# A change to a kernel

A Trainium2 kernel in raw Bass. Each change is traced through the code before it is run; then its result is given, and at the end why.

## The inputs

From the reference program:

~~~python
D_MODEL = 2048
BATCH = 1
SEQ = 256
DEPTH = 2
N_MIXERS = 2
N_RET_LAYERS = (DEPTH + 1) // 2
N_NSA_LAYERS = DEPTH // 2
EPS = 1e-6
NEG_INF = -1e30
FORCE_SCORE = 1e4
RET_HEADS = 8
RET_DK = D_MODEL // RET_HEADS
RET_DV = 2 * RET_DK
RET_QK_W = RET_HEADS * RET_DK
RET_V_W = RET_HEADS * RET_DV
RET_IN = 2 * RET_QK_W + 2 * RET_V_W
RET_CHUNK = 128
NSA_HEADS = 16
NSA_GROUPS = 4
NSA_REP = NSA_HEADS // NSA_GROUPS
NSA_DH = D_MODEL // NSA_HEADS
NSA_WIDTH = NSA_HEADS * NSA_DH
NSA_KV = NSA_GROUPS * NSA_DH
NSA_BRANCHES = 3
NSA_IN = NSA_WIDTH + 6 * NSA_KV + NSA_HEADS * NSA_BRANCHES + NSA_WIDTH
CMP_LEN = 32
CMP_STRIDE = 16
SLC_BLOCK = 64
TOP_N = 16
WINDOW = 512
Q_BLOCK = 128
kernel_name = "interleaved_retention_nsa_gated_hybrid"
_drawn_inputs = setup_inputs
def setup_inputs(seed: int = 0) -> dict:
    key = jax.random.key(seed)
    ks = jax.random.split(key, 14)
    nrm = lambda k, shape, scale: jax.random.normal(k, shape, jnp.float32) * scale
    return {
        "x": nrm(ks[0], (BATCH, SEQ, D_MODEL), 1.0),
        "norm_g": 1.0 + nrm(ks[1], (DEPTH, D_MODEL), 0.01),
        "ret_w_in": nrm(ks[2], (N_RET_LAYERS, D_MODEL, RET_IN), D_MODEL ** -0.5),
        "ret_w_out": nrm(ks[3], (N_RET_LAYERS, RET_V_W, D_MODEL), RET_V_W ** -0.5),
        "nsa_w_in": nrm(ks[4], (N_NSA_LAYERS, D_MODEL, NSA_IN), D_MODEL ** -0.5),
        "nsa_cmp_pos_k": nrm(ks[5], (N_NSA_LAYERS, CMP_LEN, NSA_DH), 0.1),
        "nsa_cmp_w1_k": nrm(ks[6], (N_NSA_LAYERS, CMP_LEN * NSA_DH, NSA_DH), (CMP_LEN * NSA_DH) ** -0.5),
        "nsa_cmp_w2_k": nrm(ks[7], (N_NSA_LAYERS, NSA_DH, NSA_DH), NSA_DH ** -0.5),
        "nsa_cmp_pos_v": nrm(ks[8], (N_NSA_LAYERS, CMP_LEN, NSA_DH), 0.1),
        "nsa_cmp_w1_v": nrm(ks[9], (N_NSA_LAYERS, CMP_LEN * NSA_DH, NSA_DH), (CMP_LEN * NSA_DH) ** -0.5),
        "nsa_cmp_w2_v": nrm(ks[10], (N_NSA_LAYERS, NSA_DH, NSA_DH), NSA_DH ** -0.5),
        "nsa_w_out": nrm(ks[11], (N_NSA_LAYERS, NSA_WIDTH, D_MODEL), NSA_WIDTH ** -0.5),
        "final_g": 1.0 + nrm(ks[12], (D_MODEL,), 0.01),
    }
def setup_inputs(seed=0):
    import zlib
    import numpy as np
    out = dict(_drawn_inputs(seed))
    spreads = {}
    factors = {'norm_g': 4.853, 'nsa_cmp_pos_k': 8.0, 'nsa_cmp_pos_v': 3.87, 'final_g': 5.806}
    for name, (base, spread) in spreads.items():
        noise = np.random.default_rng([zlib.crc32(name.encode()), seed]).standard_normal(out[name].shape)
        drawn = base * np.exp(spread * noise) if base else spread * noise
        out[name] = __import__('jax').numpy.asarray(drawn.astype(out[name].dtype))
    for name, factor in factors.items():
        out[name] = (out[name] * factor).astype(out[name].dtype)
    return out
~~~

## The kernel

This version passes the check below. Parts that the changes do not touch are left out, as marked.

~~~python
from contextlib import ExitStack
import concourse.bass as bass
from concourse import mybir
F32 = mybir.dt.float32
F32R = mybir.dt.float32r
ACT = mybir.ActivationFunctionType
ALU = mybir.AluOpType
AX = mybir.AxisListType
P = 128
EPS = 1e-6
COLS = 512
KPC = 4
RING = 4
BRANCHES = 3
CMP_LEN, CMP_STRIDE = 32, 16
RET_HEADS = 8
NSA_HEADS = 16
def known(n, value):
    return type(n) is int and n == value
def trunk(nc, x, norm_g, ret_w_in, ret_w_out, nsa_w_in, cmp_pos_k, cmp_w1_k, cmp_w2_k, cmp_pos_v,
          cmp_w1_v, cmp_w2_v, nsa_w_out, final_g, identity, decay, neg_slopes, distance,
          cmp_seen, out):
    _, S, D = x.shape
    TT = S // P
    KT = D // P
    H = RET_HEADS
    DK = D // H
    G = NSA_HEADS // 4
    R = NSA_HEADS // G
    DH = D // NSA_HEADS
    KV = G * DH
    NC = (S - CMP_LEN) // CMP_STRIDE + 1
# ... lines 33 to 35 left out
    CG = D // COLS
# ... lines 37 to 46 left out
    with ExitStack() as ctx:
        def sb(name, shape, dt=F32):
            return ctx.enter_context(nc.sbuf_tensor(name, shape, dt))
        def sem(name):
            return ctx.enter_context(nc.semaphore(name))
# ... lines 52 to 63 stand in the diff
        vw = sb("vw", [P, TT, KV])
        ident = sb("ident", [P, P])
        dist = sb("dist", [P, SCORES])
        seen = sb("seen", [P, 1])
        slopes = sb("slopes", [P, NSA_HEADS])
# ... lines 69 to 72 left out
        meansq = sb("meansq", [P, TT])
        rstd = sb("rstd", [P, 3, TT])
        minus_half = sb("minus_half", [P, TT])
        bn6 = sb("bn6", [P, TT, 6])
        mv = sb("mv", [P, TT, 2])
        eps = sb("eps", [P, TT])
        head_rstd = sb("head_rstd", [P, TT])
# ... lines 80 to 85 stand in the diff
        def piece(at, *dims):
            n = 1
            for d in dims:
                n *= d
# ... lines 90 to 99 left out
        qT = piece(5120, 2, S)
        kT = piece(5632, 2, S)
        sT = piece(6144, 3 * P)
        w1 = piece(0, CMP_LEN, DH)
        rawT = piece(4096, G, S)
# ... lines 105 to 111 left out
        silu_zT = piece(4096, R, S)
        y32 = silu_zT
        qhT = piece(5120, R, S)
# ... lines 115 to 120 left out
        pair_banks = [[ctx.enter_context(nc.psum_tensor(f"acc{a}{t}", [P, COLS], F32)) for t in range(TT)] for a in range(2)]
        side = [ctx.enter_context(nc.psum_tensor(f"side{i}", [P, COLS], F32)) for i in range(4)]
        acc = pair_banks + [side[0:2]]
        raw_in = [sem(f"raw_in{s}") for s in range(RING)]
        hi_done, lo_done = sem("hi_done"), sem("lo_done")
        first_hi, first_lo = sem("first_hi"), sem("first_lo")
        chunk_done = sem("chunk_done")
        acc_free = [sem("acc_free0"), sem("acc_free1")]
        x_in = [sem(f"x_in{j}") for j in range(CG)]
        ident_in, norm_g_in, pos_in, decays_in = sem("ident_in"), sem("norm_g_in"), sem("pos_in"), sem("decays_in")
        alibi_in = sem("alibi_in")
        w1_in, w2_in, gain_in = sem("w1_in"), sem("w2_in"), sem("gain_in")
        stored = sem("stored")
        cols_psum, cols_ready = sem("cols_psum"), sem("cols_ready")
# ... lines 135 to 155 stand in the diff
        RET_C = 16
        RET_OUT_PAIR = (1, 0, 1, 2)
        def ret_q(h):
            return 4 * h - 1 if not known(h, 0) else 0
        RET_TAIL_Q = 4 * H - 1
# ... lines 161 to 166 stand in the diff
        def nsa_chunks(g):
            return ["z"] * 4 + ([] if known(g, G - 1) else ["q"] * 4) + ([] if known(g, 0) else ["out"] * 4)
        def ret_uses(h):
            return (3 * h - 1, 3 * h - 2) if not known(h, 0) else (0, 0)
        RET_TAIL_USES = (3 * H - 1, 3 * H - 2)
        def side_reads(h):
            return 2 * h - 1
        KV_USES = (RET_TAIL_USES[0] + 2, RET_TAIL_USES[1] + 2)
        NSA_USES = (KV_USES[0] + 4, KV_USES[1] + 4)
# ... lines 176 to 183 stand in the diff
            return j % 2 if known(g, G - 1) else (j + 1) % 2
        def out_projected(g):
            return chunk_done, 4 * nsa_q(g) + len(nsa_chunks(g))
        def group_yT(g):
            return last_group_yT if known(g, G - 1) else (yT_hi, yT_lo)
        def added(n, j):
            pair = (j + n) % 2
# ... lines 191 to 193 left out
        def _(sp):
            def chunk(q, s, halves):
                if not known(q, 0):
                    sp.wait_ge(lo_done, 4 * q + s - 3)
                for to, src in halves:
                    sp.dma_start(to, src).then_inc(raw_in[s], 16)
# ... lines 200 to 247 left out
        def _(pool):
            pool.dma_start(stage[0:CMP_LEN, 1, 0:P], cmp_pos_k[0]).then_inc(pos_in, 16)
            pool.dma_start(stage[CMP_LEN:2 * CMP_LEN, 1, 0:P], cmp_pos_v[0]).then_inc(pos_in, 16)
            pool.memset(minus_half[:, :], -0.5).then_inc(const_made, 1)
            pool.wait_ge(x_in[CG - 1], 16)
# ... lines 253 to 257 left out
            def token_factor(n, tiles, step):
                pool.wait_ge(meansq_done, step + 1)
                pool.tensor_scalar(meansq[:, tiles], meansq[:, tiles], 1.0 / D, EPS, ALU.mult, ALU.add).then_inc(rstd_step, 1)
                pool.wait_ge(rstd_step, step + 1)
                pool.tensor_tensor(rstd[:, n, tiles], meansq[:, tiles], minus_half[:, tiles], ALU.pow).then_inc(rstd_done, 1)
            def head_factor(h):
                pool.wait_ge(mv_done, TT * h + TT)
                pool.tensor_tensor(head_rstd[:, :], mv[:, :, 1], eps[:, :], ALU.add).then_inc(head_rstd_step, 1)
# ... lines 266 to 272 left out
            pool.dma_start(w1, cmp_w1_k[0].rearrange("(l d) n -> d l n", d=DH)).then_inc(w1_in, 16)
# ... lines 274 to 276 left out
            pool.wait_ge(hid_psum, 1)
            pool.dma_start(w1, cmp_w1_v[0].rearrange("(l d) n -> d l n", d=DH)).then_inc(w1_in, 16)
            pool.wait_ge(cmp_psum, 1)
            pool.dma_start(w2[:, :], cmp_w2_v[0]).then_inc(w2_in, 16)
            def group_values(g):
# ... lines 282 to 285 left out
                pool.tensor_copy(vc_now[:, :], vcmp[:, bass.ds(g * DH, DH)]).then_inc(v_now_ready, 1)
# ... lines 287 to 292 left out
            pool.dma_start(final_gain, final_g.rearrange("(o d) -> o d", o=1).to_broadcast([P, D])).then_inc(gain_in, 16)
# ... lines 294 to 296 left out
        def _(act):
            def high(q, s):
                act.wait_ge(raw_in[s], 32 * q + 32)
                if not known(q, 0):
                    act.wait_ge(chunk_done, 4 * q + s - 3)
                act.copy(w_hi[:, s, :, :], w_raw[:, s, :, :]).then_inc(hi_done, 1)
            def ahead(q, c):
                high(q + (c + 2) // RING, (c + 2) % RING)
            def norm_high(layer, j):
                act.wait_ge(hT_psum, CG * layer + j + 1)
                if layer == 0 and j == 0:
                    act.wait_ge(cols_ready, 1)
                for i in range(KPC):
                    k = KPC * j + i
                    ins = act.activation(hT_hi[:, k, :], side[2 * (j % 2) + i // 2][:, (i % 2) * S:(i % 2 + 1) * S], ACT.Copy,
                                         scale=cols[:, KT * layer + k:KT * layer + k + 1])
                ins.then_inc(hT_hi_done, 1)
            def squares(n, j):
# ... lines 315 to 319 left out
                if n or j:
                    act.wait_ge(squares_done, CG * n + j)
                for t in range(TT):
                    ins = act.activation(stage[:, t, :], res[:, t, j * COLS:(j + 1) * COLS], ACT.Square, accum_out=sumsq[:, t, j:j + 1])
                ins.then_inc(squares_done, 1)
            act.dma_start(ident[:, :], identity).then_inc(ident_in, 16)
            act.dma_start(stage[0:2 * KT, 0, 0:P], norm_g.rearrange("l (k p) -> (l k) p", p=P)).then_inc(norm_g_in, 16)
            act.wait_ge(const_made, 1)
            act.activation(eps[:, :], minus_half[:, :], ACT.Square).then_inc(table_loaded, 1)
            norm_high(0, 0)
            act.wait_ge(raw_in[0], 32)
            for i in range(2):
                act.copy(w_hi[:, 0, 2 * i:2 * i + 2, :], w_raw[:, 0, 2 * i:2 * i + 2, :]).then_inc((first_hi, hi_done)[i], 1)
# ... lines 333 to 336 left out
            def high_yT(h):
                act.wait_ge(yT_psum, h + 1)
                to = last_head_yT[0] if known(h, H - 1) else yT_hi
                for i in range(2):
                    act.copy(to[:, 2 * i:2 * i + 2, :], side[2 + i][:, :].rearrange("p (a b) -> p a b", a=2)).then_inc(yT_hi_done, 1)
            def retention(h):
                first = known(h, 0)
                q = ret_q(h)
                n0 = 4 * q
                for c in range(12 if first else RET_C):
                    ahead(q, c)
# ... lines 348 to 356 stand in the diff
                            ins = act.activation(v_sb[:, t, :], acc[1][t][:, :], ACT.Copy, scale=rstd[:, 0, t:t + 1])
                        ins.then_inc(acc_free[1], 1)
                    if c == 11:
                        act.wait_ge(chunk_done, n0 + 12)
                        for t in range(TT):
                            ins = act.activation(silu_gate[:, t, :], acc[0][t][:, :], ACT.Silu, scale=rstd[:, 0, t:t + 1])
                        ins.then_inc(acc_free[0], 1)
                    if c == (11 if first else 12):
                        act.wait_ge(side_read, 1 if first else side_reads(h) + 1)
# ... lines 366 to 375 left out
                retention(h)
            retention(H - 1)
            for j in range(CG):
                ahead(RET_TAIL_Q, j)
# ... lines 380 to 390 stand in the diff
            def head_exps(g, r):
                u = R * g + r
                act.wait_ge(negmax_ready, u + 1)
                for b in range(2):
                    for t, (a, z) in enumerate(FULL):
                        act.activation(prob[:, b, a:z], prob[:, b, a:z], ACT.Exp, bias=negmax[:, t, b + 1:b + 2],
                                       accum_out=sums[:, t, b + 1:b + 2])
                for t, a in enumerate(CMP_AT):
                    ins = act.activation(prob[:, 0, a:a + NC], prob[:, 0, a:a + NC], ACT.Exp, bias=negmax[:, t, 0:1], accum_out=sums[:, t, 0:1])
                ins.then_inc(exp_done, 1)
            for c in range(4 * KV_GROUPS):
# ... lines 402 to 418 stand in the diff
                    n = 0 if c == 6 else 1
                    act.wait_ge(cmp_psum, n + 1)
                    if n == 0:
                        act.copy(ksT[:, :, 0:NC], side[3][:, 0:G * NC].rearrange("p (g c) -> p g c", g=G)).then_inc(cmp_ready, 1)
                    else:
                        act.copy(vcmp[:, :], side[3][0:NC, :]).then_inc(cmp_ready, 1)
                if c == 16:
                    act.wait_ge(w1_in, 32)
                    act.copy(yT_hi[:, 0:3, :].rearrange("p a b -> p (a b)"), gate_w.rearrange("p a b -> p (a b)")).then_inc(gw_hi, 1)
                if c == 26:
# ... lines 429 to 431 left out
                    ins.then_inc(acc_free[0], 1)
                if c == FIRST_SCORES:
                    head_exps(0, 0)
            def take_pT(g, r):
                act.wait_ge(pT_psum, R * g + r + 1)
                for b in range(2):
# ... lines 438 to 453 stand in the diff
                for t in range(TT):
                    tok = slice(t * P, (t + 1) * P)
                    act.wait_ge(y32_done, TT * g + t + 1)
                    act.copy(group_yT(g)[0][:, :, tok], y32[:, :, tok]).then_inc(nsa_hi_done, 1)
            def sparse(g):
                q = nsa_q(g)
                kinds = nsa_chunks(g)
# ... lines 461 to 476 stand in the diff
            sparse(0)
            with act.Fori(1, G - 1) as g:
                sparse(g)
            sparse(G - 1)
            for j in range(CG):
# ... lines 482 to 485 left out
            for t in range(TT):
                act.wait_ge(last_added, t + 1)
                act.wait_ge(squares_done, CG * 3 - 1 + t)
                act.activation(stage[:, t, :], res[:, t, D - COLS:D], ACT.Square, accum_out=sumsq[:, t, CG - 1:CG]).then_inc(squares_done, 1)
                act.wait_ge(rstd_done, 3 + t)
                act.wait_ge(gained_done, CG + t)
                at = gained[:, 2:4, t, :]
                act.activation(at, at, ACT.Copy, scale=rstd[:, 2, t:t + 1]).then_inc(final_act, 1)
        @block.vector
        def _(dve):
            def low(q, s):
                dve.wait_ge(hi_done, 4 * q + s + 1)
                dve.tensor_tensor(w_lo[:, s, :, :], w_raw[:, s, :, :], w_hi[:, s, :, :].bitcast(F32), ALU.subtract).then_inc(lo_done, 1)
            def ahead(q, c):
                low(q + (c + 2) // RING, (c + 2) % RING)
            def norm_low(layer, j):
                dve.wait_ge(hT_hi_done, CG * layer + j + 1)
# ... lines 503 to 507 left out
                ins.then_inc(hT_done, 1)
            def mean_square(n):
                dve.wait_ge(squares_done, CG * n + CG)
                if n:
                    dve.wait_ge(rstd_done, n)
                dve.tensor_reduce(meansq[:, :], sumsq[:, :, :], AX.X, ALU.add).then_inc(meansq_done, 1)
            def add_residual(chunk, pair, j):
                dve.wait_ge(chunk_done, chunk + 1)
                for t in range(TT):
                    at = res[:, t, j * COLS:(j + 1) * COLS]
                    ins = dve.tensor_tensor(at, acc[pair][t][:, :], at, ALU.add)
                ins.then_inc(acc_free[pair] if pair < 2 else side_read, 1)
            def take(chunk, pair, to, layer):
                dve.wait_ge(chunk_done, chunk)
                dve.wait_ge(rstd_done, layer + 1)
# ... lines 523 to 528 stand in the diff
            norm_low(0, 0)
            for i in range(2):
                dve.wait_ge((first_hi, hi_done)[i], 1)
                half = slice(2 * i, 2 * i + 2)
                dve.tensor_tensor(w_lo[:, 0, half, :], w_raw[:, 0, half, :], w_hi[:, 0, half, :].bitcast(F32), ALU.subtract).then_inc((first_lo, lo_done)[i], 1)
            norm_low(0, 1)
            low(0, 1)
            dve.wait_ge(cols_psum, 2)
            dve.tensor_copy(cols[:, 2 * KT:96], acc[1][1][:, 0:2 * CMP_LEN]).then_inc(cols_ready, 1)
            def head_stats(h):
                dve.wait_ge(o_psum, h + 1)
# ... lines 540 to 548 stand in the diff
                dve.wait_ge(acc_free[0], ret_uses(h)[0] + 2)
                dve.wait_ge(mv_done, TT * h + TT)
                for t in range(TT):
                    ins = dve.scalar_tensor_tensor(out=y_sb[:, t, :], in0=side[t][:, :], scalar=mv[:, t, 0:1], in1=silu_gate[:, t, :],
                                                   op0=ALU.subtract, op1=ALU.mult)
                ins.then_inc(side_read, 1)
# ... lines 555 to 561 left out
            def retention(h):
                first = known(h, 0)
                q = ret_q(h)
                for c in range(12 if first else RET_C):
                    ahead(q, c)
                    if first and c < 2:
                        norm_low(0, 2 + c)
# ... lines 569 to 585 stand in the diff
                        add_residual(4 * q + c, RET_OUT_PAIR[c - 12], c - 12)
                    if c == (11 if first else 12):
                        head_y(h)
                    if c == 0 and not first:
# ... lines 590 to 596 left out
            for j in range(CG):
                ahead(RET_TAIL_Q, j)
                add_residual(4 * RET_TAIL_Q + j, (j + 1) % 2, j)
# ... lines 600 to 606 stand in the diff
                    dve.wait_ge(hid_psum, n)
                pos = cols[:, 2 * KT + CMP_LEN * n:2 * KT + CMP_LEN * (n + 1)]
                for g in range(G):
                    base = rawT[:, g, 0:CMP_LEN]
# ... lines 611 to 613 left out
                ins.then_inc(window_ready, 1)
# ... lines 615 to 628 left out
            def head_probs(g, r):
# ... lines 630 to 633 left out
                dve.tensor_tensor(factor[:, :, :], sums[:, :, :], gates[:, :, bass.ds(g * R * BRANCHES + r * BRANCHES, BRANCHES)], ALU.mult).then_inc(factor_done, 1)
# ... lines 635 to 641 left out
            for c in range(4 * KV_GROUPS):
                n = 4 * KV_Q + c + 1
                if c == 27:
                    take(n, 1, vw, 1)
                ahead(KV_Q, c)
                if c == 0:
                    norm_low(1, 3)
# ... lines 649 to 655 stand in the diff
                    take(n, 0, vs, 1)
                if c == 17:
                    dve.wait_ge(gw_hi, 1)
                    dve.tensor_tensor(yT_lo[:, 0:3, :].rearrange("p a b -> p (a b)"), gate_w.rearrange("p a b -> p (a b)"),
                                      yT_hi[:, 0:3, :].rearrange("p a b -> p (a b)").bitcast(F32), ALU.subtract).then_inc(gw_done, 1)
                if c == 25:
                    dve.wait_ge(gatesT_psum, 1)
                    dve.tensor_copy(gatesT, acc[0][0][0:NG, 0:S]).then_inc(gatesT_ready, 1)
# ... lines 664 to 666 left out
                if c == 27:
                    dve.wait_ge(acc_free[0], NSA_USES[0])
                    cmp_gates = gates[:, 0, 0:NG:BRANCHES]
                    dve.tensor_scalar(cmp_gates, cmp_gates, seen[:, 0:1], None, ALU.mult).then_inc(gates_ready, 1)
                    dve.wait_ge(gates_ready, 1)
                    head_probs(0, 0)
            def combine(g):
                dve.wait_ge(zT_ready, g + 1)
                dve.wait_ge(pv_psum, g + 1)
                for t in range(TT):
                    dve.tensor_tensor(y32[:, :, t * P:(t + 1) * P], side[2 + t][:, :].rearrange("p (a b) -> p a b", a=R),
                                      silu_zT[:, :, t * P:(t + 1) * P], ALU.mult).then_inc(y32_done, 1)
# ... lines 679 to 684 left out
            def sparse(g):
                q = nsa_q(g)
                kinds = nsa_chunks(g)
                at = SLOTS[len(kinds)]
                for c, kind in enumerate(kinds):
# ... lines 690 to 694 left out
                    if c == at["values"]:
                        combine(g)
                        if "q" not in kinds:
# ... lines 698 to 705 stand in the diff
                        head_scores(g + 1, 0)
                if "q" in kinds:
                    low_y(g)
                    if at["next_factors"] == len(kinds):
# ... lines 710 to 715 left out
            for j in range(CG):
# ... lines 717 to 722 left out
                dve.wait_ge(lo_done, 4 * NSA_TAIL_Q + j + 1)
# ... lines 724 to 726 left out
            last = slice(D - COLS, D)
            for t in range(TT):
                if t == 0:
                    dve.wait_ge(last_tile0, 1)
                    dve.wait_ge(lo_done, 4 * NSA_TAIL_Q + CG)
                else:
                    dve.wait_ge(chunk_done, 4 * NSA_TAIL_Q + CG)
                dve.tensor_tensor(res[:, t, last], acc[1][t][:, :], res[:, t, last], ALU.add).then_inc(last_added, 1)
                dve.wait_ge(last_added, t + 1)
                dve.tensor_tensor(gained[:, CG - 1, t, :], res[:, t, last], final_gain[:, last], ALU.mult).then_inc(gained_done, 1)
                dve.wait_ge(squares_done, CG * 3 + t)
                dve.wait_ge(rstd_done, 2 + t)
                dve.tensor_reduce(meansq[:, t:t + 1], sumsq[:, t:t + 1, :], AX.X, ALU.add).then_inc(meansq_done, 1)
                dve.wait_ge(rstd_done, 3 + t)
                at = gained[:, 0:2, t, :]
                dve.tensor_scalar(at, at, rstd[:, 2, t:t + 1], None, ALU.mult).then_inc(final_dve, 1)
        @block.tensor
        def _(pe):
            def chunk(q, s, xT_hi, xT_lo, k0, pair, start, stop, tile_ready=None, between=None, tile0_done=None):
                n = 4 * q + s
                by_halves = known(n, 0)
                pe.wait_ge(*((first_lo, 1) if by_halves else (lo_done, n + 1)))
                for t in range(TT):
# ... lines 750 to 754 left out
                    for i in range(KPC):
                        a, z = start and i == 0, stop and i == KPC - 1
                        if by_halves and t == 0 and i == KPC // 2:
                            pe.wait_ge(lo_done, 1)
# ... lines 759 to 764 left out
                ins.then_inc(chunk_done, 1)
            def in_chunk(q, c, pair, uses, between=None):
                s = c % RING
# ... lines 768 to 773 stand in the diff
            def transpose_norm(layer, j):
                if layer == 0:
                    pe.wait_ge(x_in[j], 16)
                else:
                    pe.wait_ge(*added(1, j))
                if j >= 2:
                    pe.wait_ge(hT_done, CG * layer + j - 1)
# ... lines 781 to 786 left out
            def transpose_tiles(src, banks):
                for i in range(4):
                    for t in range(TT):
                        at = (i % 2) * S + t * P
                        ins = pe.transpose(side[banks[i // 2]][:, at:at + P], src[:, t, i * P:(i + 1) * P], ident[:, :])
                return ins
# ... lines 793 to 795 left out
            pe.transpose(acc[1][0][:, 0:2 * KT], stage[0:2 * KT, 0, 0:P], ident[0:2 * KT, 0:2 * KT]).then_inc(cols_psum, 1)
            transpose_norm(0, 1)
            pe.wait_ge(pos_in, 32)
            pe.transpose(acc[1][1][:, 0:2 * CMP_LEN], stage[0:2 * CMP_LEN, 1, 0:P], ident[0:2 * CMP_LEN, 0:2 * CMP_LEN]).then_inc(cols_psum, 1)
            def retention(h):
                first = known(h, 0)
                q = ret_q(h)
                u0, u1 = ret_uses(h)
# ... lines 804 to 822 stand in the diff
                            pe.wait_ge(hT_done, CG)
                        for i in range(2):
                            pe.matmul(side[2][:, 0:2 * P], kT[:, i, 0:P], qT[:, i, :], start=(i == 0), stop=(i == 1))
                        for i in range(2):
                            ins = pe.matmul(side[2][:, 2 * P:3 * P], kT[:, i, P:2 * P], qT[:, i, P:2 * P], start=(i == 0), stop=(i == 1))
                        ins.then_inc(sT_psum, 1)
# ... lines 829 to 834 stand in the diff
                if not first:
                    for j in range(CG):
                        if j == 0:
                            pe.wait_ge(yT_done, h)
                        if j < 3:
                            pair, uses = RET_OUT_PAIR[j], (u1 + 1, u0 + 2, u1 + 2)[j]
# ... lines 841 to 853 left out
            u0, u1 = RET_TAIL_USES
            for j in range(CG):
                out_chunk(RET_TAIL_Q, j, (j + 1) % 2, acc_free[(j + 1) % 2], (u1, u0, u1 + 1, u0 + 1)[j], *last_head_yT)
                if j == 1:
# ... lines 858 to 880 stand in the diff
                    for t, (a, z) in enumerate(FULL):
                        ins = pe.matmul(side[2 + b][:, a - extra:z], qhT[:, r, t * P:(t + 1) * P], keys[:, 0:z - a + extra], start=True, stop=True)
                ins.then_inc(score_psum, 1)
            for c in range(4 * KV_GROUPS):
# ... lines 885 to 904 stand in the diff
                    pe.wait_ge(w1_in, 32 + 16 * n)
                    for l in range(CMP_LEN):
                        ins = pe.matmul(side[2][:, 0:G * NC], w1[:, l, :], window[:, l, :], start=(l == 0), stop=(l == CMP_LEN - 1))
                    ins.then_inc(hid_psum, 1)
                if c in (6, 10):
# ... lines 910 to 912 left out
                    if n == 0:
                        pe.matmul(side[3][:, 0:G * NC], w2[:, :], hidden[:, :], start=True, stop=True).then_inc(cmp_psum, 1)
                    else:
                        pe.wait_ge(cmp_ready, 1)
# ... lines 917 to 924 stand in the diff
                    ghi = yT_hi[:, :, :].rearrange("p a b -> p (a b)")
                    glo = yT_lo[:, :, :].rearrange("p a b -> p (a b)")
                    for k in range(KT):
                        w = slice(k * NG, k * NG + P)
# ... lines 929 to 939 left out
                    head_scores(0, 0)
            def transpose_probs(g, r):
                u = R * g + r
# ... lines 943 to 950 stand in the diff
                    ins = pe.transpose(side[b][0:NC, 3 * P:4 * P], prob[:, 0, CMP_AT[b]:CMP_AT[b] + NC], ident[:, :])
                ins.then_inc(pT_psum, 1)
            def weighted_values(g):
                pe.wait_ge(pT_ready, R * g + R)
                pe.wait_ge(v_now_ready, g + 1)
                pe.wait_ge(score_read, R * g + R)
                for t, tiles in enumerate((((0, 0),), ((1, 0), (2, 1)))):
                    first = True
                    for b in range(2):
                        for tile, keys in tiles:
                            pe.matmul(side[2 + t][:, :], v_now[:, 2 * b + keys, :], pT[:, b, tile, :], start=first, stop=False)
# ... lines 962 to 971 stand in the diff
                kinds = nsa_chunks(g)
                at = SLOTS[len(kinds)]
                last = "q" not in kinds
# ... lines 975 to 983 stand in the diff
                        if j == 0:
                            pe.wait_ge(nsa_yT_done, TT * g)
                        out_chunk(q + c // 4, j, out_pair(g, j), acc_free[out_pair(g, j)], uses, between=step)
                    if c in at["probsT"]:
# ... lines 988 to 997 stand in the diff
            with pe.Fori(1, G - 1) as g:
                sparse(g)
            sparse(G - 1)
            u0, u1 = NSA_TAIL_USES
# ... lines 1002 to 1006 left out
def shape_constants(S, NC):
# ... lines 1008 to 1021 left out
    scores = [masked(d) for d in (cmp[0], tile0, cmp[1], tile1)]
# ... lines 1023 to 1030 left out
def kernel(**inputs):
# ... lines 1032 to 1038 left out
    S = given["x"].shape[1]
# ... lines 1040 to 1047 left out
~~~

## The check

Each version is built for the chip and then run in the instruction-level simulator with its race detector on. The run must end, and the outputs must be finite and agree with the reference within bounds. A version can fail by a data race, a semaphore race, a deadlock, NaN or inf, wrong values, a read of memory that it has not written, or a refusal by the build. The simulator fills memory that was never written with NaN and refuses most reads of bytes that still belong to an earlier tile.

## Change 1, to the kernel above

~~~diff
--- before.py
+++ after.py
@@ -52,12 +52,12 @@
         w_raw = sb("w_raw", [P, RING, KPC, COLS])
         w_hi = sb("w_hi", [P, RING, KPC, COLS], F32R)
         w_lo = sb("w_lo", [P, RING, KPC, COLS], F32R)
-        hT_hi = sb("hT_hi", [P, KT, S], F32R)
-        hT_lo = sb("hT_lo", [P, KT, S], F32R)
+        hT = sb("hT", [P, KT, 2, S], F32R)
         yT_hi = sb("yT_hi", [P, KPC, S], F32R)
         yT_lo = sb("yT_lo", [P, KPC, S], F32R)
         res = sb("res", [P, TT, D])
         stage = sb("stage", [P, TT, COLS])
+        rstd_row = stage[:, 0, 0:S]
         ksT = sb("ksT", [P, G, NC + S])
         kwT = sb("kwT", [P, G, S])
         vs = sb("vs", [P, TT, KV])
@@ -80,6 +80,7 @@
         negmax = sb("negmax", [P, TT, BRANCHES])
         sums = sb("sums", [P, TT, BRANCHES])
         factor = sb("factor", [P, TT, BRANCHES])
+        hT_hi, hT_lo = hT[:, :, 0, :], hT[:, :, 1, :]
         last_head_yT = hT_hi[:, KT - KPC:KT, :], hT_lo[:, KT - KPC:KT, :]
         last_group_yT = hT_hi[:, 0:KPC, :], hT_lo[:, 0:KPC, :]
         arena = sb("arena", [P, 7616])
@@ -135,21 +136,20 @@
         hT_psum, hT_hi_done, hT_done = sem("hT_psum"), sem("hT_hi_done"), sem("hT_done")
         squares_done, meansq_done, rstd_step, rstd_done = sem("squares_done"), sem("meansq_done"), sem("rstd_step"), sem("rstd_done")
         const_made, table_loaded = sem("const_made"), sem("table_loaded")
-        qkT_psum, qT_ready, kT_ready = sem("qkT_psum"), sem("qT_ready"), sem("kT_ready")
+        qT_ready = sem("qT_ready")
         sT_psum, sT_ready, o_psum = sem("sT_psum"), sem("sT_ready"), sem("o_psum")
         stats_done, mv_done, head_rstd_step, head_rstd_done = sem("stats_done"), sem("mv_done"), sem("head_rstd_step"), sem("head_rstd_done")
         side_read = sem("side_read")
         y_ready = sem("y_ready")
         yT_psum, yT_hi_done, yT_done = sem("yT_psum"), sem("yT_hi_done"), sem("yT_done")
-        rawT_psum, rawT_ready = sem("rawT_psum"), sem("rawT_ready")
+        rstd_row_psum, rstd_row_ready = sem("rstd_row_psum"), sem("rstd_row_ready")
         window_ready, hid_psum, hid_ready, cmp_psum, cmp_ready = sem("window_ready"), sem("hid_psum"), sem("hid_ready"), sem("cmp_psum"), sem("cmp_ready")
         gw_hi, gw_done, gates_psum, gates_ready = sem("gw_hi"), sem("gw_done"), sem("gates_psum"), sem("gates_ready")
         gatesT_psum, gatesT_ready = sem("gatesT_psum"), sem("gatesT_ready")
-        qh_psum, qh_ready = sem("qh_psum"), sem("qh_ready")
         score_psum, score_read, negmax_ready, exp_done = sem("score_psum"), sem("score_read"), sem("negmax_ready"), sem("exp_done")
         recip_done, factor_done, prob_ready = sem("recip_done"), sem("factor_done"), sem("prob_ready")
         pT_psum, pT_ready, v_now_ready, pv_psum = sem("pT_psum"), sem("pT_ready"), sem("v_now_ready"), sem("pv_psum")
-        zT_psum, zT_ready = sem("zT_psum"), sem("zT_ready")
+        zT_ready = sem("zT_ready")
         y32_done, nsa_hi_done, nsa_yT_done = sem("y32_done"), sem("nsa_hi_done"), sem("nsa_yT_done")
         last_tile0, last_added = sem("last_tile0"), sem("last_added")
         gained_done, final_dve, final_act = sem("gained_done"), sem("final_dve"), sem("final_act")
@@ -161,6 +161,13 @@
         KV_Q = RET_TAIL_Q + 1
         KV_COLS = [D + i * KV for i in range(4)] + [0, D + 4 * KV, D + 5 * KV]
         KV_GROUPS = len(KV_COLS)
+        def kv_taken(i):
+            pair = (i + 1) % 2
+            return acc_free[pair], KV_USES[pair] + i // 2 + 1
+        def q_taken(g):
+            return (acc_free[0], nsa_uses(g)[0] + 1)
+        def z_taken(g):
+            return (acc_free[1], nsa_uses(g)[1] + 1)
         def nsa_q(g):
             return KV_Q + KV_GROUPS + 3 * g - (0 if known(g, 0) else 1)
         NSA_TAIL_Q = nsa_q(G - 1) + 2
@@ -176,8 +183,8 @@
         def nsa_uses(g):
             first = known(g, 0)
             return tuple(u if first else u + 3 * g - 2 for u in NSA_USES)
-        SLOTS = {12: dict(scores=(1, 3, 5), factors=(2, 4, 6), probsT=(1, 3, 5, 7), zT=6, values=8, qT=9, next=10, next_factors=11),
-                 8: dict(scores=(0, 2, 4), factors=(1, 3, 5), probsT=(0, 2, 4, 6), zT=5, values=7, qT=7, next=7, next_factors=8)}
+        SLOTS = {12: dict(scores=(1, 3, 5), factors=(2, 4, 6), probsT=(1, 3, 5, 7), values=8, next=10, next_factors=11),
+                 8: dict(scores=(0, 2, 4), factors=(1, 3, 5), probsT=(0, 2, 4, 6), values=7, next=7, next_factors=8)}
         FIRST_SCORES = 4 * KV_GROUPS - 3
         NSA_TAIL_USES = (nsa_uses(G - 1)[0] + 2, nsa_uses(G - 1)[1] + 3)
         def out_pair(g, j):
@@ -348,9 +355,9 @@
                     if first and c < 2:
                         norm_high(0, 2 + c)
                         squares(0, 2 + c)
-                    if c == 4:
-                        act.wait_ge(qkT_psum, h + 1)
-                        act.copy(qT, side[0][:, :].rearrange("p (a b) -> p a b", a=2)).then_inc(qT_ready, 1)
+                    if c == 3:
+                        act.wait_ge(chunk_done, n0 + 4)
+                        act.copy(qT, acc[0][0][:, :].rearrange("p (a b) -> p a b", a=2)).then_inc(qT_ready, 1)
                     if c == 7:
                         act.wait_ge(chunk_done, n0 + 8)
                         for t in range(TT):
@@ -380,11 +387,6 @@
                 if j:
                     norm_high(1, j - 1)
                 squares(1, j)
-            def take_q(g):
-                act.wait_ge(qh_psum, g + 1)
-                for i in range(2):
-                    ins = act.activation(qhT[:, 2 * i:2 * i + 2, :], side[i][:, :].rearrange("p (a b) -> p a b", a=2), ACT.Copy, scale=float(DH) ** -0.5)
-                ins.then_inc(qh_ready, 1)
             def compress(n):
                 act.wait_ge(hid_psum, n + 1)
                 act.activation(hidden[:, :], side[2][:, 0:G * NC], ACT.Silu).then_inc(hid_ready, 1)
@@ -402,17 +404,10 @@
                 ahead(KV_Q, c)
                 if c == 0:
                     norm_high(1, 3)
-                if c == 20:
-                    take_q(0)
-                if c in (4, 8, 12, 24):
-                    n = (4, 8, 12, 24).index(c)
-                    to = (rawT, rawT, ksT[:, :, NC:NC + S], kwT[:, :, :])[n]
-                    act.wait_ge(rawT_psum, n + 1)
-                    if n == 1:
-                        act.wait_ge(window_ready, 1)
-                    for i in range(2):
-                        ins = act.copy(to[:, 2 * i:2 * i + 2, :], side[i][:, :].rearrange("p (a b) -> p a b", a=2))
-                    ins.then_inc(rawT_ready, 1)
+                if c == 3:
+                    act.wait_ge(rstd_row_psum, 1)
+                    act.wait_ge(squares_done, 2 * CG)
+                    act.copy(rstd_row, side[0][:, 0:S]).then_inc(rstd_row_ready, 1)
                 if c in (5, 9):
                     compress(0 if c == 5 else 1)
                 if c in (6, 10):
@@ -438,16 +433,9 @@
                     act.copy(pT[:, b, :, r * P:(r + 1) * P], side[b][:, 0:3 * P].rearrange("p (a b) -> p a b", a=3))
                     ins = act.copy(pTc[0:NC, b, r * P:(r + 1) * P], side[b][0:NC, 3 * P:4 * P])
                 ins.then_inc(pT_ready, 1)
-            def take_z(q):
-                act.wait_ge(chunk_done, 4 * q + 4)
-                for t in range(TT):
-                    ins = act.activation(stage[:, t, :], acc[1][t][:, :], ACT.Silu, scale=rstd[:, 1, t:t + 1])
-                ins.then_inc(acc_free[1], 1)
-            def take_zT(g):
-                act.wait_ge(zT_psum, g + 1)
-                for i in range(2):
-                    ins = act.copy(silu_zT[:, 2 * i:2 * i + 2, :], side[i][:, :].rearrange("p (a b) -> p a b", a=2))
-                ins.then_inc(zT_ready, 1)
+            def silu_z(g):
+                act.wait_ge(*z_taken(g))
+                act.activation(silu_zT, silu_zT, ACT.Silu).then_inc(zT_ready, 1)
             def high_y(g):
                 if not known(g, 0) and not known(g, G - 1):
                     act.wait_ge(*out_projected(g))
@@ -461,16 +449,12 @@
                 at = SLOTS[len(kinds)]
                 for c, kind in enumerate(kinds):
                     ahead(q, c)
-                    if c == 3:
-                        take_z(q)
+                    if c == 4:
+                        silu_z(g)
                     if c in at["probsT"]:
                         take_pT(g, at["probsT"].index(c))
                     if c in at["scores"]:
                         head_exps(g, at["scores"].index(c) + 1)
-                    if c == at["zT"]:
-                        take_zT(g)
-                    if c == at["qT"] and "q" in kinds:
-                        take_q(g + 1)
                     if c == at["next"] and "q" in kinds:
                         head_exps(g + 1, 0)
                 high_y(g)
@@ -523,6 +507,13 @@
                 for t in range(TT):
                     ins = dve.tensor_scalar(to[:, t, :], acc[pair][t][:, :], rstd[:, layer, t:t + 1], None, ALU.mult)
                 ins.then_inc(acc_free[pair], 1)
+            def take_T(chunk, pair, to, scale=1.0):
+                dve.wait_ge(chunk_done, chunk)
+                for i in range(2):
+                    row = bass.AP(rstd_row.tensor, rstd_row.offset, [rstd_row.ap[0], [0, 2], [1, S]])
+                    ins = dve.scalar_tensor_tensor(out=to[:, 2 * i:2 * i + 2, :], in0=acc[pair][i][:, :].rearrange("p (a b) -> p a b", a=2),
+                                                   scalar=scale, in1=row, op0=ALU.mult, op1=ALU.mult)
+                ins.then_inc(acc_free[pair], 1)
             dve.wait_ge(cols_psum, 1)
             dve.tensor_copy(cols[:, 0:2 * KT], acc[1][0][:, 0:2 * KT]).then_inc(cols_ready, 1)
             dve.wait_ge(cols_ready, 1)
@@ -540,9 +531,6 @@
                 for t in range(TT):
                     dve.bn_stats(bn6[:, t, :], side[t][:, :]).then_inc(stats_done, 1)
                 dve.wait_ge(stats_done, TT * h + TT)
-                if known(h, 0):
-                    dve.wait_ge(table_loaded, 1)
-                dve.memset(eps[:, :], EPS)
                 for t in range(TT):
                     dve.bn_aggr(mv[:, t, :], bn6[:, t, :]).then_inc(mv_done, 1)
             def head_y(h):
@@ -569,17 +557,18 @@
                     if first and c == 1:
                         mean_square(0)
                     if c == 3:
-                        take(4 * q + 4, 0, stage, 0)
-                    if c == 4:
-                        dve.wait_ge(qkT_psum, h + 1)
-                        dve.tensor_copy(kT, side[1][:, :].rearrange("p (a b) -> p a b", a=2)).then_inc(kT_ready, 1)
+                        dve.wait_ge(chunk_done, 4 * q + 4)
+                        dve.tensor_copy(kT, acc[0][1][:, :].rearrange("p (a b) -> p a b", a=2)).then_inc(acc_free[0], 1)
                     if c == 5:
                         dve.wait_ge(sT_psum, h + 1)
                         if first:
                             dve.wait_ge(decays_in, 16)
+                            dve.wait_ge(rstd_done, 1)
                         mask = decays[:, bass.ds(h, 1), :].rearrange("p a b -> p (a b)")
-                        dve.tensor_tensor(sT[:, 0:2 * P], side[2][:, 0:2 * P], mask, ALU.mult)
-                        dve.tensor_tensor(sT[:, 2 * P:3 * P], side[2][:, 2 * P:3 * P], mask[:, 0:P], ALU.mult).then_inc(sT_ready, 1)
+                        for t, (a, z) in enumerate(((0, 2 * P), (2 * P, 3 * P))):
+                            ins = dve.scalar_tensor_tensor(out=sT[:, a:z], in0=side[2][:, a:z], scalar=rstd[:, 0, t:t + 1], in1=mask[:, 0:z - a],
+                                                           op0=ALU.mult, op1=ALU.mult)
+                        ins.then_inc(sT_ready, 1)
                     if c == 8:
                         head_stats(h)
                     if c >= 12:
@@ -600,7 +589,7 @@
                 if j:
                     norm_low(1, j - 1)
             def make_window(n):
-                dve.wait_ge(rawT_ready, n + 1)
+                dve.wait_ge(*kv_taken(n))
                 if n == 0:
                     dve.wait_ge(cols_ready, 2)
                 if n:
@@ -649,7 +638,14 @@
                 if c == 1:
                     mean_square(1)
                 if c in (3, 7, 11, 19, 23):
-                    take(n, (c // 4 + 1) % 2, stage, 1)
+                    if c == 3:
+                        dve.wait_ge(rstd_row_ready, 1)
+                    if c == 7:
+                        dve.wait_ge(window_ready, 1)
+                    if c == 19:
+                        dve.wait_ge(hid_psum, 2)
+                    to = {3: rawT, 7: rawT, 11: ksT[:, :, NC:NC + S], 19: qhT, 23: kwT}[c]
+                    take_T(n, (c // 4 + 1) % 2, to, float(DH) ** -0.5 if c == 19 else 1.0)
                 if c in (4, 8):
                     make_window(c // 4 - 1)
                 if c == 15:
@@ -698,8 +694,10 @@
                             low_y(g)
                     if kind == "out":
                         add_residual(4 * q + c, out_pair(g, c % 4), c % 4)
+                    if c == 3:
+                        take_T(4 * q + 4, 1, silu_zT)
                     if c == 7 and "q" in kinds:
-                        take(4 * q + 8, 0, stage, 1)
+                        take_T(4 * q + 8, 0, qhT, float(DH) ** -0.5)
                     if c in at["scores"]:
                         head_scores(g, at["scores"].index(c) + 1)
                     if c == at["next"] and "q" in kinds:
@@ -768,6 +766,26 @@
                 if s == 0 and not known(uses, 0):
                     pe.wait_ge(acc_free[pair], uses)
                 chunk(q, s, hT_hi, hT_lo, KPC * s, pair, s == 0, s == RING - 1, None, between)
+            def chunk_T(q, c, pair, uses, between=None):
+                s = c % RING
+                if s == 0 and not known(uses, 0):
+                    pe.wait_ge(acc_free[pair], uses)
+                n = 4 * q + s
+                by_halves = known(n, 0)
+                pe.wait_ge(*((first_lo, 1) if by_halves else (lo_done, n + 1)))
+                for i in range(KPC):
+                    k = KPC * s + i
+                    if i == KPC // 2 and between:
+                        between()
+                    if by_halves and i == KPC // 2:
+                        pe.wait_ge(lo_done, 1)
+                    for m in range(4):
+                        o = acc[pair][m // 2][:, (m % 2) * S:(m % 2 + 1) * S]
+                        w = slice(m * P, (m + 1) * P)
+                        pe.matmul(o, w_hi[:, s, i, w], hT[:, k, 0, :], start=(k == 0 and m % 2 == 0), stop=False)
+                        pe.matmul(o, w_hi[:, s, i, w], hT[:, k, 1, :], start=False, stop=False)
+                        ins = pe.matmul(o, w_lo[:, s, i, w], hT[:, k, 0, :], start=False, stop=(k == KT - 1 and m % 2 == 1))
+                ins.then_inc(chunk_done, 1)
             def out_chunk(q, j, pair, free, uses, hi=yT_hi, lo=yT_lo, tile_ready=None, between=None, tile0_done=None):
                 pe.wait_ge(free, uses)
                 chunk(q, j, hi, lo, 0, pair, True, True, tile_ready, between, tile0_done)
@@ -804,19 +822,14 @@
                 for c in range(12):
                     if first and c < 4:
                         pe.wait_ge(hT_done, c + 1)
-                    in_chunk(q + c // 4, c, (0, 1, 0)[c // 4], (u0, u1, u0 + 1)[c // 4])
+                    (chunk_T if c < 4 else in_chunk)(q + c // 4, c, (0, 1, 0)[c // 4], (u0, u1, u0 + 1)[c // 4])
                     if first and c < 2:
                         transpose_norm(0, 2 + c)
                     if c == 0 and not first:
                         transpose_y(h - 1)
                     if c == 4:
+                        pe.wait_ge(qT_ready, h + 1)
                         pe.wait_ge(acc_free[0], u0 + 1)
-                        if not first:
-                            pe.wait_ge(side_read, side_reads(h))
-                        transpose_tiles(stage, (0, 1)).then_inc(qkT_psum, 1)
-                    if c == 5:
-                        pe.wait_ge(qT_ready, h + 1)
-                        pe.wait_ge(kT_ready, h + 1)
                         if not first:
                             pe.wait_ge(yT_done, h)
                         else:
@@ -829,6 +842,8 @@
                     if c == 8:
                         pe.wait_ge(sT_ready, h + 1)
                         pe.wait_ge(acc_free[1], u1 + 1)
+                        if not first:
+                            pe.wait_ge(side_read, side_reads(h))
                         pe.matmul(side[0][:, :], sT[:, 0:P], v_sb[:, 0, :], start=True, stop=True)
                         pe.matmul(side[1][:, :], sT[:, P:2 * P], v_sb[:, 0, :], start=True, stop=False)
                         pe.matmul(side[1][:, :], sT[:, 2 * P:3 * P], v_sb[:, 1, :], start=False, stop=True).then_inc(o_psum, 1)
@@ -858,23 +873,17 @@
                     pe.wait_ge(side_read, 2 * H - 1)
                 if j:
                     transpose_norm(1, j - 1)
-            def transpose_q(g, in_stage):
-                pe.wait_ge(*in_stage)
-                if known(g, 0):
-                    pe.wait_ge(rawT_ready, 3)
-                else:
-                    pe.wait_ge(pT_ready, R * g)
-                transpose_tiles(stage, (0, 1)).then_inc(qh_psum, 1)
             def head_scores(g, r):
                 u = R * g + r
                 if not known(u, 0):
                     pe.wait_ge(score_read, u)
                 if r == 0:
-                    pe.wait_ge(qh_ready, g + 1)
                     if known(g, 0):
                         pe.wait_ge(cmp_ready, 2)
-                        pe.wait_ge(rawT_ready, 4)
+                        for i in (2, 4, 5):
+                            pe.wait_ge(*kv_taken(i))
                     else:
+                        pe.wait_ge(*q_taken(g - 1))
                         pe.wait_ge(y32_done, TT * g)
                 for b, (keysT, extra) in enumerate(((ksT, NC), (kwT, 0))):
                     keys = keysT[:, bass.ds(g, 1), :].rearrange("p a b -> p (a b)")
@@ -885,20 +894,15 @@
                 i = c // 4
                 if c < 4:
                     pe.wait_ge(hT_done, CG + c + 1)
-                in_chunk(KV_Q + i, c, (i + 1) % 2, (KV_USES[1] + i // 2, KV_USES[0] + i // 2)[i % 2])
+                (in_chunk if i in (3, 6) else chunk_T)(KV_Q + i, c, (i + 1) % 2, (KV_USES[1] + i // 2, KV_USES[0] + i // 2)[i % 2])
                 if c == 0:
                     transpose_norm(1, 3)
-                if c in (4, 8, 12, 24):
-                    n = (4, 8, 12, 24).index(c)
-                    before = c // 4 - 1
-                    pe.wait_ge(acc_free[(before + 1) % 2], KV_USES[(before + 1) % 2] + before // 2 + 1)
-                    if n == 0:
-                        pe.wait_ge(hT_done, 2 * CG)
-                    elif n < 3:
-                        pe.wait_ge(rawT_ready, n)
-                    else:
-                        pe.wait_ge(qh_ready, 1)
-                    transpose_tiles(stage, (0, 1)).then_inc(rawT_psum, 1)
+                if c == 2:
+                    pe.wait_ge(rstd_done, 2)
+                    pe.wait_ge(hT_done, 2 * CG - 1)
+                    for t in range(TT):
+                        ins = pe.matmul(side[0][:, t * P:(t + 1) * P], rstd[:, 1, t:t + 1].to_broadcast([P, P]), ident[:, :], start=True, stop=True)
+                    ins.then_inc(rstd_row_psum, 1)
                 if c in (5, 9):
                     n = c // 4 - 1
                     pe.wait_ge(window_ready, n + 1)
@@ -917,8 +921,6 @@
                         for g in range(G):
                             ins = pe.matmul(side[3][0:NC, g * DH:(g + 1) * DH], hidden[:, g * NC:(g + 1) * NC], w2[:, :], start=True, stop=True)
                         ins.then_inc(cmp_psum, 1)
-                if c == 20:
-                    transpose_q(0, (acc_free[1], KV_USES[1] + 3))
                 if c == 24:
                     pe.wait_ge(gw_done, 1)
                     pe.wait_ge(acc_free[0], NSA_USES[0] - 1)
@@ -943,8 +945,6 @@
                 pe.wait_ge(prob_ready, u + 1)
                 if not known(u, 0):
                     pe.wait_ge(pT_ready, u)
-                if r and SLOTS[len(nsa_chunks(g))]["zT"] < SLOTS[len(nsa_chunks(g))]["probsT"][r]:
-                    pe.wait_ge(zT_ready, g + 1)
                 for b in range(2):
                     for i, at in enumerate((FULL[0][0], FULL[1][0], FULL[1][0] + P)):
                         pe.transpose(side[b][:, i * P:(i + 1) * P], prob[:, b, at:at + P], ident[:, :])
@@ -962,10 +962,6 @@
                             first = False
                     ins = pe.matmul(side[2 + t][:, :], vc_now[:, :], pTc[0:NC, t, :], start=False, stop=True)
                 ins.then_inc(pv_psum, 1)
-            def transpose_z(g, heads):
-                pe.wait_ge(acc_free[1], nsa_uses(g)[1] + 1)
-                pe.wait_ge(pT_ready, R * g + heads)
-                transpose_tiles(stage, (0, 1)).then_inc(zT_psum, 1)
             def sparse(g):
                 q = nsa_q(g)
                 u0, u1 = nsa_uses(g)
@@ -975,9 +971,9 @@
                 for c, kind in enumerate(kinds):
                     step = (lambda: weighted_values(g)) if c == at["values"] else None
                     if kind == "z":
-                        in_chunk(q, c, 1, u1)
+                        chunk_T(q, c, 1, u1)
                     elif kind == "q":
-                        in_chunk(q + 1, c, 0, u0, step)
+                        chunk_T(q + 1, c, 0, u0, step)
                     else:
                         j = c % 4
                         uses = (u0, u1 + 1, u0 + 1, u1 + 2)[j] if last else (u1 + 1, u0 + 1, u1 + 2, u0 + 2)[j]
@@ -988,10 +984,6 @@
                         transpose_probs(g, at["probsT"].index(c))
                     if c in at["scores"]:
                         head_scores(g, at["scores"].index(c) + 1)
-                    if c == at["zT"]:
-                        transpose_z(g, sum(x <= c for x in at["probsT"]))
-                    if c == at["qT"] and not last:
-                        transpose_q(g + 1, (acc_free[0], u0 + 1))
                     if c == at["next"] and not last:
                         head_scores(g + 1, 0)
             sparse(0)
~~~

### Trace

1. The diff in order.
- Buffers: `hT_hi` and `hT_lo` become views of one `hT`; `rstd_row` is `stage[:, 0, 0:S]`.
- Semaphores `qkT_psum`, `kT_ready`, `rawT_*`, `qh_*`, `zT_psum` go; `rstd_row_psum` and `rstd_row_ready` arrive. Helpers `kv_taken`, `q_taken`, `z_taken` arrive; `SLOTS` loses `zT` and `qT`.
- ACT: q is copied from `acc[0][0]` at c == 3; `take_q`, `take_z`, `take_zT` and the rawT copies go; a `rstd_row` copy and `silu_z` arrive.
- DVE: `take_T` arrives; the `eps` memset and its `table_loaded` wait go; kT is copied from `acc[0][1]`; sT is scaled by `rstd[:, 0, t]`; raw, ks, kw, qh and z are taken transposed.
- PE: `chunk_T`, a `rstd_row` matmul into `side[0]`, changed waits, no `transpose_tiles(stage, ...)`.

2. `hT` views. `[P, KT, 2, S]` holds the same 2 * KT * S elements per partition as the two old tensors. `hT[:, k, 0, :]` is `hT_hi[:, k, :]`, written by `norm_high`. No growth in space.

3. `chunk_T`. For k = 0, m = 0 starts bank `acc[pair][0]`, m = 1 has start False at columns 256 to 511, m = 2 starts `acc[pair][1]`, m = 3 follows. Does m = 1 overwrite? The Trainium skill's PSUM page says a start clears the bits of the whole 2 KiB bank on the written quadrants, so m = 1's first product finds clear bits and overwrites. The m = 0 start at k = 0 occurs once, before m = 1. Closed.

4. Retention pair 0. DVE copies kT from `acc[0][1]` and increments `acc_free[0]`; ACT reads `acc[0][0]` and increments only `qT_ready`. PE reuses the pair at c = 8, after c == 4's `pe.wait_ge(qT_ready, h + 1)` and `pe.wait_ge(acc_free[0], u0 + 1)`. Both readers are covered. `acc_free[0]` still gets one increment here, so the `ret_uses` counts stand.

5. Side banks in retention. `side[0]` and `side[1]` are written at c == 8, where `side_read >= 2h - 1` now stands, covering `head_y(h - 1)`. For h = 0, `side[2]` at c == 4 waits for `hT_done >= CG`. Closed.

6. `rstd[:, 0, :]`. Pool writes it: `tensor_tensor(rstd[:, n, tiles], ...).then_inc(rstd_done, 1)`. Who orders its first readers? DVE's new reader at c == 5 has `dve.wait_ge(rstd_done, 1)`. ACT's reader is v at c == 7: `act.wait_ge(chunk_done, n0 + 8)`, then `activation(v_sb..., scale=rstd[:, 0, t:t + 1])`. The printed ACT block has no `rstd_done` wait. Formerly the chain was `take(..., stage, 0)` waiting `rstd_done`, then `acc_free[0]`, PE's transpose, `qkT_psum`, and ACT's wait at c == 4. Every link of that is removed.

7. Does a replacement chain exist for h = 0? ACT needs `chunk_done >= 8`, the chunk of index 7. That PE chunk needs `lo_done >= 8`. `ahead(q, c)` handles index c + 2, so index 7 is lowered by DVE at c = 5. In the loop body `ahead(q, c)` stands first, before the `rstd_done` wait of c == 5. `lo_done` 8 therefore carries nothing of Pool's power operation. The first lowered chunk behind that wait is index 8, at c = 6, and ACT does not wait for its matmuls until c = 11.

8. Other PE waits up to index 7: `hT_done` up to 4 comes from `norm_low(0, j)`. `qT_ready` 1 comes from ACT. `acc_free[0]` comes from the kT copy at DVE c == 3, before the `rstd_done` wait. Pair 1 has uses 0 and no wait. PE's wait for `sT_ready`, which would carry `rstd_done`, stands at c == 8 after chunk 8. No chain through PE.

9. ACT's own waits up to c = 7: `high` for index 9 waits `raw_in` and `chunk_done >= 6`. SP refilled that slot after `lo_done >= 6`, lowered at DVE c = 3. `squares(0, j)` cannot wait for `rstd_done` 1, since `mean_square(0)` needs all four squares first. `const_made` precedes Pool's power operation. Four ACT lines (333 to 336) are left out; `norm_high(0, 1)`, `high(0, 1)`, `squares(0, 0)` and `squares(0, 1)` must be issued between the printed parts, which leaves little room for such a wait. On the printed lines nothing orders ACT's read of `rstd[:, 0]` after Pool's write: a race.

10. `eps`. ACT writes `activation(eps, minus_half, ACT.Square)`, which is 0.25. The DVE memset to `EPS` = 1e-6 was the only other printed write. Pool still computes `mv[:, :, 1] + eps`. With q unscaled by its token factor the exact term would be `EPS` divided by rstd squared, near 1e-6. So 0.25 is added instead. How large is the variance? With norm_g near 4.85, q, k and v have standard deviation near 4.9, so q.k over 256 terms is near 376; if a 1/16 factor lies in `decays` (lines left out), 23.5 remains and the output variance from one key alone is of order 10^4. Then 0.25 changes most rows by less than about 1e-5, more where an early token has a small q.k. The value is wrong in intent, but exceeding the bounds is uncertain.

11. `rstd_row`. PE multiplies broadcast `rstd[:, 1, t]` by `ident`: out[m, n] = rstd[n], correct. `side[0]` was last read for `norm_high(1, 2)` and `norm_low(1, 2)`; `hT_done >= 2 * CG - 1` = 7 covers it. ACT waits `squares_done >= 8` before writing into `stage`. DVE waits `rstd_row_ready` at c == 3. PE's c = 3 wait `hT_done >= 8` also covers `side[2]` for the compression at c = 5.

12. `take_T` has one PSUM input and one SBUF input, legal by the PSUM page. The two banks hold heads 0, 1 and 2, 3, matching `to[:, 2 * i:2 * i + 2, :]`. At c = 7 `window_ready` 1 guards rawT. ksT, qhT and kwT are covered at `head_scores(0, 0)` by `kv_taken` of 2, 4 and 5, asking `acc_free[1]` for base + 2, `acc_free[0]` for base + 3 and `acc_free[1]` for base + 3, in step with i // 2 + 1.

13. Sparse groups. `silu_z` waits `z_taken(g)` and increments `zT_ready`, which `combine` awaits. `low_y(g)` precedes the next `take_T` into the aliased y32. `q_taken(g - 1)` matches the first pair-0 increment of the previous group. No cycle appears.

14. Ranking. The unordered ACT read in steps 6 to 9 is met in head 0, before any output exists, and no printed wait covers it on any path. The wrong `eps` of step 10 would show only in the comparison, and may stay inside the bounds. The forecast is a data race on `rstd[:, 0, :]` between Pool's write and ACT's scaling of v.

Verdict before the run: it fails with a data race (chance of passing: 17 in 100).

### Result

The version failed with a data race.

~~~text
RaceCondition: Single-core race (core 0)
READ(rstd) without proper synchronization with prior op WRITE(rstd) which is Pool instruction #14, but this READ is only synchronized with Pool instructions through #7.
Prior Instruction I-677 :  PL TensorTensor wait:S[rstd_step]>=1 out=[dt.float32@rstd_set:[[6, 128], [1, 2]]] in=[dt.float32@meansq_set:[[2, 128], [1, 2]], dt.float32@minus_half_set:[[2, 128], [1, 2]]] op=AluOpType.pow  update:S[rstd_done]++1
Current Instruction I-823 : ACT Activation wait:S[chunk_done]>=8 out=[dt.float32@arena_set+2048:[[7616, 128], [1, 512]]] in=[dt.float32@acc10_set:[[512, 128], [1, 512]], 0, dt.float32@rstd_set:[[6, 128], [1, 1]], 0] func=ActivationFunctionType.Copy 
~~~

## Trying a fix

Steps 6 to 9 found it: I-677 is Pool's `pow` into `rstd`, instruction 14; I-823 is ACT's scaling of v, whose `chunk_done` 8 carries Pool only through 7. ACT needs `rstd_done` 1. Step 10's wrong `eps`, a second fault, is restored at its deleted lines.

~~~diff
--- before.py
+++ after.py
@@ -360,4 +360,6 @@
                         act.copy(qT, acc[0][0][:, :].rearrange("p (a b) -> p a b", a=2)).then_inc(qT_ready, 1)
                     if c == 7:
+                        if first:
+                            act.wait_ge(rstd_done, 1)
                         act.wait_ge(chunk_done, n0 + 8)
                         for t in range(TT):
@@ -532,4 +534,7 @@
                     dve.bn_stats(bn6[:, t, :], side[t][:, :]).then_inc(stats_done, 1)
                 dve.wait_ge(stats_done, TT * h + TT)
+                if known(h, 0):
+                    dve.wait_ge(table_loaded, 1)
+                dve.memset(eps[:, :], EPS)
                 for t in range(TT):
                     dve.bn_aggr(mv[:, t, :], bn6[:, t, :]).then_inc(mv_done, 1)
~~~

ACT's wait in head 0 orders every later ACT read of `rstd[:, 0]`. Its four squares are issued before c == 7, so no cycle forms, and the second `rstd_done` increment depends on later ACT squares. The memset returns as in the passing version, before `mv_done`. The remaining risk is a hidden race over arena pieces, whose aliases are partly left out, or over `stage`. Chance of passing: 77 in 100.

The patched version passed the check.

The run confirms that the patched version passes; it was not run on a chip. The wait cures the race and keeps the change's new paths. Moving DVE's `dve.wait_ge(rstd_done, 1)` before the kT copy at c == 3 would do too. The memset was not run alone, so it is not proven needed. It sets `EPS`, where q without its token factor asks for `EPS` divided by rstd squared. The calls of the first two squares are left out, but they must come before c == 0: `squares(0, 2)` there waits for `squares_done` 2, and the version before the change passes.

## Why change 1 failed

A read needs a semaphore path from the prior write on another engine; the message asks for that order. Before the change, `take(4 * q + 4, 0, stage, 0)` waited for `rstd_done`, and its `acc_free[0]` increment reached ACT through PE's transpose and `qkT_psum`. A chip has the same missing order: the Trainium skill's architecture page says engines run in parallel and calls unsynchronized access to the same memory a real hazard. Whether the timing would expose stale factors is not run.

The trace in hindsight. The forecast was right, by the right cause. Steps 6 to 9 decided it.

Step 6, "The printed ACT block has no `rstd_done` wait", is false: `act.wait_ge(rstd_done, 3 + t)` stands in the final loop, far too late. Step 6, "Every link of that is removed", is also false: PE's `pe.wait_ge(acc_free[0], u0 + 1)` stays, but the increment it awaits no longer follows `rstd_done`.

Step 7, "until c = 11", is false: `high` for index 12 waits `chunk_done` >= 9 at c = 10, still after c = 7.

Step 9's doubt over four left-out ACT lines is settled by the message. Step 10's `eps` of 0.25 is replaced by `EPS` in the patched version; the effect of 0.25 on the outputs was not run.

Step 12 swaps two semaphores if its list follows the order 2, 4, 5: `kv_taken(4)` asks `acc_free[1]` for base + 3 and `kv_taken(5)` asks `acc_free[0]` for base + 3. The three waits as a set are as it says.

To carry over. When a scaled copy is replaced by an unscaled one, its wait on the scale's producer goes too. Trace whether other engines reading that scale relied on that wait through later semaphores, and check that any new wait stands before the work whose increments they await, or that they wait on the scale's producer themselves.
